# A change to a kernel

A Trainium2 kernel in raw Bass. Each change is traced through the code before it is run; then its result is given, and at the end why.

## The inputs

From the reference program:

~~~python
D_MODEL = 1024
BATCH = 1
SEQ = 256
DEPTH = 1
HEAD_DIM = 64
BRANCH_WIDTH = D_MODEL // 2
N_BRANCHES = 4
N_HEADS = BRANCH_WIDTH // HEAD_DIM
SSM_HEADS = N_HEADS
SSM_GROUPS = 2
SSM_STATE = 128
SSM_CONV = 4
SSM_CHUNK = 256
SSM_BC = SSM_GROUPS * SSM_STATE
SSM_CONV_DIM = BRANCH_WIDTH + 2 * SSM_BC
MOBA_BLOCK = 256
MOBA_TOPK = 3
MOBA_Q_CHUNK = 64
FOX_Q_BLOCK = 128
SWA_WINDOW = 128
SWA_KV_HEADS = 2
REL_BUCKETS = 32
REL_MAX_EXACT = REL_BUCKETS // 2
REL_MAX_DISTANCE = 1024
N_BIAS_HEADS = 2 * N_HEADS
D_FF = 256 * math.ceil(8 * D_MODEL / 3 / 256)
NORM_EPS = 1e-6
SPLIT_SIZES = (
    BRANCH_WIDTH,
    SSM_CONV_DIM,
    SSM_HEADS,
    3 * BRANCH_WIDTH,
    3 * BRANCH_WIDTH,
    N_HEADS,
    BRANCH_WIDTH,
    2 * SWA_KV_HEADS * HEAD_DIM,
    N_BRANCHES * D_MODEL,
)
D_IN_PROJ = sum(SPLIT_SIZES)
SPLIT_POINTS = [int(v) for v in np.cumsum(SPLIT_SIZES)[:-1]]
CHUNK = 64
Q_BLOCK = 128
N_MIX_HEADS = D_MODEL // HEAD_DIM
RWKV_DECAY_LORA = 64
def setup_inputs(seed=0):
    out = dict(first_inputs(seed))
    for name, value in second_inputs(seed + 1).items():
        if name != "x":
            out[name + "_2"] = value
    return out
def setup_inputs(seed=0):
    import zlib
    import numpy as np
    out = dict(_drawn_inputs(seed))
    spreads = {}
    factors = {'conv_b': 3.3,
     'sinks': 2.795,
     'rwkv_w2_2': 6.622,
     'rwkv_a0_2': 4.159,
     'rwkv_k_k_2': 118.866,
     'rwkv_k_a_2': 3.15,
     'rwkv_gn_g_2': 15.496,
     'rwkv_gn_b_2': 39.949,
     'mla_q_norm_g_2': 8.0,
     'mla_kv_norm_g_2': 8.0,
     'mla_q_qk_g_2': 8.0,
     'mla_k_qk_g_2': 8.0,
     'gdn_o_norm_g_2': 13.124,
     'ln_ffn_g_2': 3.564,
     'rwkv_r_k_2': 4.069}
    for name, (base, spread) in spreads.items():
        noise = np.random.default_rng([zlib.crc32(name.encode()), seed]).standard_normal(out[name].shape)
        drawn = base * np.exp(spread * noise) if base else spread * noise
        out[name] = jnp.asarray(drawn.astype(out[name].dtype))
    for name, factor in factors.items():
        out[name] = (out[name] * factor).astype(out[name].dtype)
    return out
~~~

## The kernel

This version passes the check below. Parts that the changes do not touch are left out, as marked.

~~~python
from contextlib import ExitStack
import concourse.bass as bass
from concourse import mybir
F32 = mybir.dt.float32
F32R = mybir.dt.float32r
I32 = mybir.dt.int32
ALU = mybir.AluOpType
ACT = mybir.ActivationFunctionType
AX_X = mybir.AxisListType.X
P = 128
S = 256
TT = S // P
D = 1024
KD = D // P
HD = 64
NH = 8
# ... lines 17 to 19 left out
NRING = 3
SLOT = 4096
# ... lines 22 to 27 left out
CHUNKS = [("in1", i, w) for i, w in enumerate([KD * 384] + [KD * 512] * 10)]
CHUNKS += [("gate", i, KD * 512) for i in range(8)]
CHUNKS += [("branch", i, 4 * D) for i in range(4)]
CHUNKS += [("out1", i, KD * 512) for i in range(2)]
CHUNKS += [("ffn1", i, KD * 512) for i in range(FF1_CHUNKS)]
CHUNKS += [("down1", i, min(4, FF1_KT - 4 * i) * D) for i in range((FF1_KT + 3) // 4)]
CHUNKS += [("in2", i, KD * {0: 416, 3: 396}.get(i, 512)) for i in range(7)]
CHUNKS += [("out2", i, KD * 512) for i in range(2)]
CHUNKS += [("ffn2", i, KD * 512) for i in range(FF2_CHUNKS)]
CHUNKS += [("down2", i, 4 * D) for i in range(FF2_KT // 4)]
CHUNK_AT = {(n, i): k for k, (n, i, _) in enumerate(CHUNKS)}
OFFSET = [0]
for _n, _i, _w in CHUNKS:
    OFFSET.append(OFFSET[-1] + P * _w)
JOBS = [("in1", i, j) for i in range(11) for j in range(2)]
JOBS += [("gate", i, j) for i in range(8) for j in range(2)]
# ... lines 44 to 49 left out
JOB_AT = {j: k for k, j in enumerate(JOBS)}
SPLIT_IN2 = 3
SPLIT = ("in1", "branch", "out1", "ffn1", "down1", "out2", "ffn2", "down2")
PIECE = 2048
# ... lines 54 to 59 stand in the diff
           ("q_norm", 2), ("kv_norm", 1), ("g_conv", 36), ("g_alog", 1), ("g_dtb", 1), ("o_norm", 1),
           ("q_qk", 96), ("k_qk", 96), ("w2a2", 384), ("g2", 384), ("uq", 768), ("ukv", 512),
           ("inv_freq", 16), ("strict", 128), ("incl", 128), ("levels", LEVELS * 128), ("blockones", 128), ("pair_rows", 384)]
CONSTS = [("ident", 128), ("causal", 256), ("ssd_mask", 384), ("mla_mask", 256), ("ones", 256)]
TABLES = [("onehot", 384), ("table_mask", 384)]
def columns(table):
    at, out = 0, {}
    for name, n in table:
        out[name] = (at, at + n)
        at += n
    return out, at
# ... lines 71 to 74 left out
UNITS = [(b, h) for b in (2, 0, 1, 3) for h in range(NH)]
# ... lines 76 to 78 left out
def weight_slots(kind, index):
    k = CHUNK_AT[kind, index]
    return k % NRING, k // NRING + 1
TOKEN_CHUNKS = [("in1", 5), ("in1", 9), ("in1", 10), ("out1", 0), ("out1", 1), ("out2", 0), ("out2", 1)]
def pieces_before(kind, index, j, counted):
    return sum(1 for p in PIECES[:PIECE_AT[kind, index, j] + 1] if p[0] in counted)
# ... lines 85 to 123 left out
FILL_AT = {name: k for k, (name, _) in enumerate(FILLS)}
# ... lines 125 to 129 left out
def build(nc, x, weights, params, params2, consts, tables, rel_bias, norm_final, positions, table_dram, out):
    with ExitStack() as ctx:
        def sb(name, shape, dt=F32):
            return ctx.enter_context(nc.sbuf_tensor(name, shape, dt))
        sems = {}
        def sem(name):
            if name not in sems:
                sems[name] = ctx.enter_context(nc.semaphore(name))
            return sems[name]
        places = {}
        def placed(name, shape):
            places[name] = (nc.sbuf_base + 31) // 32 * 32
# ... lines 142 to 148 stand in the diff
        PRM = sb("PRM", [P, NP1])
        CST = sb("CST", [P, NC])
# ... lines 151 to 157 stand in the diff
        one_minus_mu = sb("one_minus_mu", [P, 11])
        ARENA = placed("ARENA", [P, 26112])
        OVER_HT, OVER_HN = over("OVER_HT", "HT", 0, [KD, S]), over("OVER_HN", "HN", 0, [KD, S])
        FIRST_HIGH, FIRST_LOW = over("FIRST_HIGH", "BIAS", 0, [KD, S]), over("FIRST_LOW", "BIAS", KD * S, [KD, S])
        IN2_HIGH, IN2_LOW = over("IN2_HIGH", "ARENA", 11008, [KD, S]), over("IN2_LOW", "ARENA", 13056, [KD, S])
        W_HIGH = [[over(f"W_HIGH{b}{i}", "ARENA", at, [PIECE]) for i, at in enumerate(ats)]
                  for b, ats in enumerate(((10240, 14336), (0, 2048), (2816, 4864)))]
        W_LOW = [[over(f"W_LOW{b}{i}", "ARENA", at, [PIECE]) for i, at in enumerate(ats)]
                 for b, ats in enumerate(((12288, 24064), (4096, 6144), (6912, 8960)))]
        HID1_HIGH, HID1_LOW = over("HID1_HIGH", "ARENA", 0, [FF1_KT, S]), over("HID1_LOW", "ARENA", 16384, [FF1_KT, S])
        HID2_HIGH, HID2_LOW = over("HID2_HIGH", "ARENA", 8192, [FF2_KT, S]), over("HID2_LOW", "ARENA", 16384, [FF2_KT, S])
        def area(at, *shape):
            n = 1
            for v in shape:
                n *= v
            a = ARENA[:, at:at + n]
            if len(shape) == 2:
                a = a.rearrange("p (a b) -> p a b", a=shape[0])
            return a
# ... lines 177 to 179 left out
        P2 = BIAS[:, :, :].rearrange("p a b -> p (a b)")
# ... lines 181 to 183 left out
        def cst(name):
            a, b = CCOL[name]
            return CST[:, a:b]
        TBL = ARENA[:, 8192:8192 + NT]
# ... lines 188 to 190 left out
        ident = cst("ident")
        ones = cst("ones")
        GT = area(0, TT, 4 * D)
# ... lines 194 to 197 left out
        BQ1, BK1 = area(12288, 4, S), area(13312, 4, S)
        DQ1, DK1 = area(14336, 4, S), area(15360, S)
# ... lines 200 to 212 stand in the diff
        RZ = area(0, 11, S)
        LO, K3, V3, R3 = RZ[:, 0:2, :], RZ[:, 2:5, :], RZ[:, 5:8, :], RZ[:, 8:11, :]
# ... lines 215 to 222 left out
        AT, TM, TTM, PM = [area(15872 + 1536 * i, NM, P) for i in range(4)]
# ... lines 224 to 243 left out
        def job_bank(job):
            return BK[JOB_AT[job] % 4]
        def fill_arrived(eng, name):
            eng.wait_ge(sem("fills_written"), FILL_AT[name] + 1)
# ... lines 248 to 250 left out
        def wait_fill_out(eng, name):
            f = FILL_AT[name]
            eng.wait_ge(sem(f"fill_out{FILLS[f][1]}"), FILL_USES[f] + 1)
        def job_arrived(eng, job):
            eng.wait_ge(sem("jobs_written"), JOB_AT[job] + 1)
            return job_bank(job)
        def job_out(ins, job):
            ins.then_inc(sem(f"job_out{JOB_AT[job] % 4}"), 1)
        def wait_job_out(eng, job):
            j = JOB_AT[job]
            eng.wait_ge(sem(f"job_out{j % 4}"), j // 4 + 1)
        def piece_parts(k):
            kind = PIECES[k][0]
            rows = {"branch": 4, "down1": 2, "down2": 2}.get(kind, KD)
# ... lines 265 to 267 left out
        def piece_source(k):
            kind, i, j = PIECES[k]
            width = CHUNKS[CHUNK_AT[kind, i]][2]
            rows = {"branch": 4, "down1": width // D, "down2": width // D}.get(kind, KD)
            w = rings[weight_slots(kind, i)[0]][:, 0:width].rearrange("p (k n) -> p k n", k=rows)
# ... lines 273 to 276 left out
        def wait_piece_used(eng, k):
            kind, i, j = PIECES[k]
            if (kind, i) in TOKEN_CHUNKS and j == 0:
                eng.wait_ge(sem("first_halves"), TOKEN_CHUNKS.index((kind, i)) + 1)
            elif kind in ("ffn1", "ffn2", "in1", "in2"):
                eng.wait_ge(sem("jobs_written"), JOB_AT[kind, i, j] + 1)
            elif kind == "branch":
                eng.wait_ge(sem("jobs_written"), JOB_AT[kind, i, 2 * j + 1] + 1)
            elif kind in ("out1", "out2"):
                eng.wait_ge(sem("jobs_written"), JOB_AT[kind, i, 1] + 1)
            elif PIECES[k + 1:k + 2] and PIECES[k + 1][0] == kind:
# ... lines 288 to 293 stand in the diff
        NU = len(UNITS)
        block = ctx.enter_context(nc.Block())
        @block.sync
        def _(sp):
            for k, (kind, i, width) in enumerate(CHUNKS):
                if k >= NRING:
                    was, n = CHUNKS[k - NRING][0:2]
                    if (was, n, 0) in PIECE_AT:
                        sp.wait_ge(sem("pieces_split"), max(PIECE_AT[p] for p in PIECES if p[:2] == (was, n)) + 1)
                    else:
                        sp.wait_ge(sem("jobs_written"), max(JOB_AT[j] for j in JOBS if j[:2] == (was, n)) + 1)
                if k == 1:
                    sp.wait_ge(sem("consts_in"), 16 * 3)
                src = weights[OFFSET[k]:OFFSET[k + 1]].rearrange("(p n) -> p n", p=P)
                sp.dma_start(rings[k % NRING][:, 0:width], src).then_inc(sem(f"weights_in{k % NRING}"), 16)
            for b in range(4):
                wait_fill_out(sp, ("down2", b))
                tt, dc = divmod(b, 2)
# ... lines 312 to 315 left out
        NEGM, RSUM, RREC, ESINK = [STAT[:, 8 + 4 * i:12 + 4 * i].rearrange("p (u t) -> p u t", u=2) for i in range(4)]
# ... lines 317 to 326 left out
        def _(pe):
            state = {"fill": 0, "job": 0, "operand": None}
            def wait_operand(k):
                if state["operand"] is not None:
                    if k % 2 == 0:
                        wait_fill_out(pe, (*state["operand"], k // 2))
                    if k == KD - 1:
                        state["operand"] = None
            def open_fill(name):
                f = state["fill"]
# ... lines 337 to 341 left out
            def close_fill(ins):
                state["fill"] += 1
                ins.then_inc(sem("fills_written"), 1)
            def open_job(job):
                j = state["job"]
                assert JOBS[j] == job, (JOBS[j], job)
                if j >= 4:
                    pe.wait_ge(sem(f"job_out{j % 4}"), j // 4)
                return BK[j % 4]
            def close_job(ins):
                state["job"] += 1
                ins.then_inc(sem("jobs_written"), 1)
            def chunk(kind, i, k, n):
                slot, turn = weight_slots(kind, i)
                pe.wait_ge(sem(f"weights_in{slot}"), 16 * turn)
                return rings[slot][:, 0:k * n].rearrange("p (k n) -> p k n", k=k)
            def product_f(o, w, a, n=P):
# ... lines 359 to 369 stand in the diff
                for b in range(4):
                    banks.append(open_fill(("norm", n, b)))
                    state["fill"] += 1
# ... lines 373 to 381 left out
                state["operand"] = ("norm", n)
# ... lines 383 to 386 left out
            def product3(o, left, right, first=True, last=True):
                n = len(left[0])
                for k in range(n):
                    wait_operand(k)
                    for a, b in ((0, 0), (0, 1), (1, 0)):
                        ins = pe.matmul(o, left[a][k], right[b][k], start=(first and k == 0 and a + b == 0),
                                        stop=(last and k == n - 1 and a == 1))
                return ins
            def f_jobs_split(kind, i, high=OVER_HT, low=OVER_HN):
# ... lines 396 to 411 left out
            def t_jobs_split(kind, i, high, low, late=False):
                for j in range(2):
# ... lines 414 to 422 left out
                    for tt in range(TT):
# ... lines 424 to 433 left out
                        if j:
                            ins.then_inc(sem("jobs_written"), 1)
# ... lines 436 to 443 left out
            first = (FIRST_HIGH, FIRST_LOW)
# ... lines 445 to 480 left out
            def scores(u):
                br, h = ALL_UNITS[u]
                if u >= 2:
                    pe.wait_ge(sem("scores_read"), u - 1)
# ... lines 485 to 520 left out
            def values(u):
                br, h = ALL_UNITS[u]
                if br == 0:
# ... lines 524 to 528 left out
                V, a = {0: (XDT, h * HD), 1: (BV1, h * HD), 2: (CV1, h * HD), 3: (DV1, (h // 4) * HD),
                        4: (VM, h * HD)}[br]
                o = BK[7][:, (u % 2) * P:(u % 2 + 1) * P]
                pt = PT_[:, u % 2, :]
                pe.matmul(o[:, 0:HD], pt[:, 0:P], V[:, 0, a:a + HD], start=True, stop=True)
# ... lines 534 to 559 stand in the diff
                if i == 0:
                    pe.wait_ge(sem("ya_ready"), 2)
                    pe.wait_ge(sem("heads_done"), NU)
# ... lines 563 to 570 left out
            def branch_product(i):
                wait_fill_out(pe, ("y_T", i, 0))
                wait_fill_out(pe, ("y_T", i, 1))
                for dc in range(2):
                    w = split_piece("branch", i, dc)
                    for tt in range(TT):
                        o = open_job(("branch", i, 2 * dc + tt))
                        close_job(product3(o[:, :], [[part[:, k, tt * P:(tt + 1) * P] for k in range(4)]
                                                     for part in (YT_HIGH[i % 2], YT_LOW[i % 2])],
                                           [[part[:, k, :] for k in range(4)] for part in w]))
# ... lines 581 to 585 left out
            def down(kind, high, low, nk, ready, fills):
# ... lines 587 to 590 left out
                for c in range(nk // 2):
                    w = split_piece(kind, c // 2, c % 2)
                    for k in range(2):
                        t = 2 * c + k
                        ready(t)
                        for tt in range(TT):
                            for dc in range(2):
                                ins = product3(o[2 * tt + dc][:, :],
                                               [[part[:, t, tt * P:(tt + 1) * P]] for part in (high, low)],
                                               [[part[:, k, dc * 512:(dc + 1) * 512]] for part in w],
                                               first=(t == 0), last=(t == nk - 1))
# ... lines 602 to 628 left out
            close_job(ins)
            w = split_piece("in2", 0, 1)
            o = open_job(("in2", 0, 1))
            product3(o[:, 0:S], [[part[:, k, 0:P] for k in range(KD)] for part in w],
                     [[part[:, k, :] for k in range(KD)] for part in stream2])
            for tt in range(TT):
                ins = product3(o[:, S + tt * ROPE:S + (tt + 1) * ROPE],
                               [[part[:, k, tt * P:(tt + 1) * P] for k in range(KD)] for part in stream2],
                               [[part[:, k, P:P + ROPE] for k in range(KD)] for part in w])
            close_job(ins)
# ... lines 639 to 644 left out
            def head_sums(names, src, ready, count):
                pe.wait_ge(sem(ready), count)
                for o, t, last in tile_slots(names):
                    ins = pe.matmul(o, prm2("blockones", 0, P), src[:, t, :], start=True, stop=True)
                    if last:
# ... lines 650 to 652 left out
            o = open_fill(("mla_ss",))
            for t in range(2):
# ... lines 655 to 661 stand in the diff
                for j, t in enumerate(tiles):
                    ins = pe.matmul(o[:, j * S:(j + 1) * S], prm2("w2a2", t * P, P)[pb:pb + HD, :],
# ... lines 664 to 666 left out
            for o, t, last in tile_slots([("rw_g", 0), ("rw_g", 1)]):
                ins = pe.matmul(o, prm2("g2", t * P, P), LO[:, 1, :], start=True, stop=True)
                if last:
# ... lines 670 to 681 left out
            w = chunk("in2", 3, KD, 396)
            o = open_job(("in2", 3, 0))
            for t in range(2):
                ins = product_f(o[:, t * S:(t + 1) * S], w, t * P)
            close_job(ins)
            close_job(product_f(open_job(("in2", 3, 1))[:, 0:S], w, 2 * P))
# ... lines 688 to 716 left out
            pe.wait_ge(sem("heads_done"), NU + MH)
# ... lines 718 to 925 left out
            for b in range(4):
                pe.wait_ge(sem(f"fill_out{b}"), sum(bank == b for _, bank in FILLS))
# ... lines 928 to 948 left out
        def _(act):
# ... lines 950 to 957 left out
            def root(n, src, dst, ready, done):
                act.wait_ge(sem(ready), n)
                act.activation(dst, src, ACT.Sqrt).then_inc(sem(done), 1)
            def norm_stats(m):
# ... lines 962 to 976 left out
                if m != 2:
                    act.wait_ge(sem("rstd_ready"), m + 1)
                    act.activation(HN[:, 1, :], X[:, 1, :], ACT.Copy, scale=RSTD[:, 1:2]).then_inc(sem("hn1_ready"), 1)
            def split_high(k):
                if k >= len(PIECES):
                    return
                kind, i, _ = PIECES[k]
                slot, turn = weight_slots(kind, i)
                act.wait_ge(sem(f"weights_in{slot}"), 16 * turn)
                if k >= 2:
                    wait_piece_used(act, k - 2)
                act.activation(piece_parts(k)[0], piece_source(k), ACT.Copy).then_inc(sem("pieces_high"), 1)
            def norm_gains(n):
                gain = [prm("norm_mix", 0, 8), prm("norm_ffn", 0, 8), prm("ln_mix", 0, 8), prm("ln_ffn", 0, 8)][n]
                high = (FIRST_HIGH, OVER_HT, IN2_HIGH, OVER_HT)[n]
                for b in range(4):
                    o = fill_arrived(act, ("norm", n, b))
                    for j in range(2):
                        k = 2 * b + j
                        ins = act.activation(high[:, k, :], o[:, j * S:(j + 1) * S], ACT.Copy, scale=gain[:, k:k + 1])
                    ins.then_inc(sem("operand_high"), 1)
            def stage(job, reader):
                o = job_arrived(act, job)
                n = len(stage_readers)
                if n >= 2:
                    act.wait_ge(sem(stage_readers[n - 2][0]), stage_readers[n - 2][1])
                stage_readers.append(reader)
# ... lines 1004 to 1009 stand in the diff
                if n < 8 and half == 0:
                    split_high(2 * job[1] + job[2] + 2)
                o = stage(job, ("conv_sum", min(n + 2, 17))) if half == 0 else job_bank(job)
                if n >= 2:
                    act.wait_ge(sem("conv_done"), n - 1)
                src = o[:, half * S:(half + 1) * S]
                if n < 8:
                    ins = act.activation(ACC[:, n % 2, :], src, ACT.Identity, bias=bias, scale=w[3])
                else:
                    ins = act.activation(ACC[:, n % 2, :], src, ACT.Copy, scale=w[3])
                ins.then_inc(sem("conv_tap"), 1)
                if half and release:
                    act.wait_ge(sem("conv_tap"), n + 1)
                    act.sem_inc(sem(f"job_out{JOB_AT[job] % 4}"), 1)
            def conv_tanh(n):
                act.wait_ge(sem("conv_sum"), n + 1)
                act.activation(TH[:, n % 2, :], ACC[:, n % 2, :], ACT.Tanh).then_inc(sem("conv_tanh"), 1)
            def convs(first, last):
                for n in range(first, last):
                    conv_tap(n)
                    if n > first:
                        conv_tanh(n - 1)
                conv_tanh(last - 1)
            def take(job, dst, scale=1.0):
                o = job_arrived(act, job)
                job_out(act.activation(dst, o[:, :], ACT.Copy, scale=scale), job)
            def take_fill(name, dst, n, scale=1.0, rows=P):
                o = fill_arrived(act, name)
                fill_out(act.activation(dst, o[0:rows, 0:n], ACT.Copy, scale=scale), name)
# ... lines 1039 to 1053 left out
            act.activation(EALOG[0:NH, :], prm("a_log")[0:NH, :], ACT.Exp).then_inc(sem("a_ready"), 1)
# ... lines 1055 to 1059 left out
            for i, dst, scale in ((4, flat(CK1[:, 0:2, :]), 1.0), (5, CV1[:, 0, :], 1.0),
                                  (6, flat(DQ1[:, 0:2, :]), 0.125), (7, flat(BQ1[:, 0:2, :]), 0.125),
                                  (8, flat(BK1[:, 0:2, :]), 1.0), (9, BV1[:, 0, :], 1.0)):
                split_high(2 * i + 1)
# ... lines 1064 to 1069 stand in the diff
            def exps(u):
                br, h = ALL_UNITS[u]
                act.wait_ge(sem("scores_read"), u + 1)
# ... lines 1073 to 1079 left out
                if br == 0:
                    act.activation(p, s, ACT.Exp).then_inc(sem("probs_ready"), 1)
                    return
                if br == 3:
                    act.activation(ESINK[:, u % 2, :], NEGM[:, u % 2, :], ACT.Exp, bias=prm("sinks", h))
                for tt, (c0, c1) in enumerate(((0, P), (P, 384))):
                    ins = act.activation(p[:, c0:c1], s[:, c0:c1], ACT.Exp, bias=NEGM[:, u % 2, tt:tt + 1],
                                         scale=-1.0, accum_out=RSUM[:, u % 2, tt:tt + 1])
                ins.then_inc(sem("probs_ready"), 1)
            def take_probs_T(u):
                if ALL_UNITS[u][0] == 0:
                    return
                act.wait_ge(sem("probsT_written"), attention_units(u + 1))
# ... lines 1093 to 1098 stand in the diff
                    exps(u)
                if u >= 1:
                    take_probs_T(u - 1)
                if u == 18:
                    act.wait_ge(sem("ya_gated"), 1)
                    for tt in range(TT):
                        act.activation(SQ1[:, tt, :], YB[0][:, tt, :], ACT.Square,
                                       accum_out=SUMSQ[:, tt:tt + 1]).then_inc(sem("ya_sums"), 1)
                if u == 20:
                    root(1, MEANSQ, RMS, "ya_means", "ya_roots")
# ... lines 1109 to 1119 stand in the diff
                for b in range(2):
                    o = fill_arrived(act, ("y_T", i, b))
                    if i >= 2:
                        job_arrived(act, ("branch", i - 2, 3))
                    for j in range(2):
                        ins = act.activation(YT_HIGH[i % 2][:, 2 * b + j, :], o[:, j * S:(j + 1) * S], ACT.Copy,
                                             scale=prm("ssm_norm", 2 * b + j) if i == 0 else 1.0)
# ... lines 1127 to 1135 left out
            for b in range(4):
                o = fill_arrived(act, ("mix_T", b))
                act.activation(flat(OVER_HT[:, 2 * b:2 * b + 2, :]), o[:, :], ACT.Copy)\
# ... lines 1139 to 1145 left out
            for c in range(FF1_CHUNKS):
# ... lines 1147 to 1151 left out
                act.activation(SG[:, c % 2, :], o[:, :], ACT.Tanh, scale=0.5).then_inc(sem("ffn_tanh"), 1)
# ... lines 1153 to 1196 left out
            act.activation(LO[:, 1, :], LO[:, 1, :], ACT.Tanh, scale=0.5).then_inc(sem("lora_by_act"), 1)
# ... lines 1198 to 1216 left out
            act.activation(BETA, BETA, ACT.Tanh, scale=0.5).then_inc(sem("beta_tanh"), 1)
# ... lines 1218 to 1227 left out
            act.activation(E3[:, :, :], GM[:, :, :], ACT.Exp, scale=-1.0).then_inc(sem("decay_exp"), 1)
# ... lines 1229 to 1235 left out
            act.activation(GGT[:, 0, :], o[:, S:2 * S], ACT.Tanh, scale=0.5).then_inc(sem("gg_tanh"), 1)
            o = job_arrived(act, ("in2", 6, 1))
            act.activation(flat(GGT[:, 1:3, :]), o[:, :], ACT.Tanh, scale=0.5).then_inc(sem("gg_tanh"), 1)
# ... lines 1239 to 1275 left out
            act.activation(OVER_HN[:, 0:5, :], YT2[:, 0:5, :], ACT.Copy).then_inc(sem("y2_high"), 1)
# ... lines 1277 to 1281 left out
            for t in range(3):
                act.wait_ge(sem("y2_ready"), 2 + t)
                act.activation(OVER_HN[:, 5 + t, :], YT2[:, 5 + t, :], ACT.Copy).then_inc(sem("y2_high"), 1)
# ... lines 1285 to 1306 left out
        def _(dve):
# ... lines 1308 to 1333 left out
            def split_low(k):
# ... lines 1335 to 1337 left out
                high, low = piece_parts(k)
                dve.tensor_tensor(low, piece_source(k), high.bitcast(F32), ALU.subtract)\
                    .then_inc(sem("pieces_split"), 1)
            def norm_gains(n):
                gain = [prm("norm_mix", 0, 8), prm("norm_ffn", 0, 8), prm("ln_mix", 0, 8), prm("ln_ffn", 0, 8)][n]
                high, low = {0: (FIRST_HIGH, FIRST_LOW), 2: (IN2_HIGH, IN2_LOW)}.get(n, (OVER_HT, OVER_HN))
# ... lines 1344 to 1363 left out
            def conv_taps(n):
                job, half, _ = conv_tile(n)
                w, _ = conv_weights(n)
# ... lines 1367 to 1415 left out
            dve.tensor_scalar(DECAY, SPX[:, 0:S], EALOG[0:NH, :], -1.0, ALU.mult, ALU.mult).then_inc(sem("dt_ready"), 1)
            dve.wait_ge(sem("dt_ready"), 1)
            dve.tensor_tensor_scan(ACUM, ones[0:NH, :], DECAY, 0.0, ALU.mult, ALU.add)
            dve.tensor_tensor_scan(FCUM, ones[0:NH, :], SPX[:, S:2 * S], 0.0, ALU.mult, ALU.subtract)\
# ... lines 1420 to 1422 left out
            fill_out(dve.tensor_copy(DTT, o[:, 0:TT * NH]), ("dt_T",))
# ... lines 1424 to 1427 left out
            for tt in range(TT):
                o = fill_arrived(dve, ("xs_T", tt))
                src = o[:, :].rearrange("p (h w) -> p h w", h=NH)
                dst = [t[:, tt, :].rearrange("p (h w) -> p h w", h=NH) for t in (XDT, YB[0])]
                dve.tensor_tensor(dst[0], src, bc(DTT[:, tt * NH:(tt + 1) * NH].unsqueeze(2), [P, NH, HD]), ALU.mult)
                fill_out(dve.tensor_tensor(dst[1], src, bc(prm("d_skip", 0, NH).unsqueeze(2), [P, NH, HD]), ALU.mult),
                         ("xs_T", tt))
            for i, dst, scale in ((4, flat(CK1[:, 2:4, :]), 1.0), (5, CV1[:, 1, :], 1.0),
                                  (6, flat(DQ1[:, 2:4, :]), 0.125), (7, flat(BQ1[:, 2:4, :]), 0.125),
                                  (8, flat(BK1[:, 2:4, :]), 1.0), (9, BV1[:, 1, :], 1.0)):
# ... lines 1438 to 1443 stand in the diff
                job_out(dve.scalar_tensor_tensor(out=SILZ[:, tt, :], in0=SILZ[:, tt, :], scalar=1.0, in1=o[:, :],
                                                 op0=ALU.add, op1=ALU.mult), ("in1", 10, tt))
            def bias_scores(u):
                br, h = ALL_UNITS[u]
                dve.wait_ge(sem("scores_written"), u + 1)
                if u >= 2:
                    dve.wait_ge(sem("probs_ready"), u - 1)
                o, s = BK[4 + u % 2], SB_[:, u % 2, :]
# ... lines 1452 to 1458 stand in the diff
                dve.tensor_tensor_reduce(s[:, P:384], o[:, P:384], m, -1.0, init, ALU.add, ALU.min,
                                         NEGM[:, u % 2, 1:2]).then_inc(sem("scores_read"), 1)
            def finish_head(u):
                br, h = ALL_UNITS[u]
                dve.wait_ge(sem("heads_written"), u + 1)
                o = BK[7][:, (u % 2) * P:(u % 2 + 1) * P].rearrange("p (t w) -> p t w", t=TT)
                y = (YM if br == 4 else YB[br])[:, :, h * HD:(h + 1) * HD]
                if br == 0:
                    dve.tensor_tensor(y, o, y, ALU.add).then_inc(sem("heads_done"), 1)
                    return
                if br == 3:
# ... lines 1470 to 1473 left out
            def normalise_ssd(u):
# ... lines 1475 to 1477 left out
                                             op1=ALU.mult).then_inc(sem("ya_gated"), 1)
                elif u == 19:
                    dve.wait_ge(sem("ya_sums"), 2)
                    dve.tensor_scalar(MEANSQ, SUMSQ, 1.0 / BW, EPS, ALU.mult, ALU.add).then_inc(sem("ya_means"), 1)
                elif u == 21:
                    dve.wait_ge(sem("ya_roots"), 1)
                    link(dve.reciprocal(RSTD, RMS))
                    for tt in range(TT):
# ... lines 1486 to 1495 stand in the diff
                    normalise_ssd(u)
                if u == 27:
                    split_low(PIECE_AT["branch", 0, 0])
            def take_y_T(i):
                for b in range(2):
                    o = fill_arrived(dve, ("y_T", i, b))
                    dve.wait_ge(sem("y_high"), 2 * i + b + 1)
                    for j in range(2):
                        k = 2 * b + j
                        ins = dve.scalar_tensor_tensor(out=YT_LOW[i % 2][:, k, :], in0=o[:, j * S:(j + 1) * S],
                                                       scalar=prm("ssm_norm", k) if i == 0 else 1.0,
                                                       in1=YT_HIGH[i % 2][:, k, :].bitcast(F32),
                                                       op0=ALU.mult, op1=ALU.subtract)
# ... lines 1509 to 1512 left out
            for i in range(4):
                for j in range(4):
                    dc, tt = divmod(j, 2)
                    job = ("branch", i, j)
                    if tt and (i, dc) != (3, 1):
                        split_low(PIECE_AT["branch", i, dc] + 2)
                    o = job_arrived(dve, job)
                    g = GT[:, tt, i * D + dc * 512:i * D + (dc + 1) * 512]
# ... lines 1521 to 1559 left out
            for c in range(FF1_CHUNKS):
# ... lines 1561 to 1571 left out
                dve.sem_inc(sem(f"job_out{JOB_AT['ffn1', c, 1] % 4}"), 1)
# ... lines 1573 to 1653 left out
            dve.tensor_tensor(E3[:, :, :], GM[:, :, :], LW[:, :, :], ALU.subtract).then_inc(sem("decay_sums"), 1)
# ... lines 1655 to 1768 left out
            def delta_rule_part(lv):
# ... lines 1770 to 1794 left out
                else:
                    for name, a, b in ((("beta", 0), 0, 2), (("beta", 1), 2, 3)):
                        o = fill_arrived(dve, name)
                        src = o[:, 0:(b - a) * S]
# ... lines 1799 to 1806 left out
            def start_inverse(groups=range(3)):
                for g in groups:
                    tt, at = TTM[:, 4 * g:4 * g + 4, :], AT[:, 4 * g:4 * g + 4, :]
# ... lines 1810 to 1861 left out
            def subtract_state(name, rhs):
                for par in range(2):
                    o = fill_arrived(dve, (name, par))
                    r = rhs[:, 1, :].rearrange("p (t q w) -> p q t w", q=2, w=HD)[:, par]
                    src = o[:, 0:3 * HD].rearrange("p (t w) -> p t w", t=3)
# ... lines 1867 to 1923 left out
            def hidden2_low(q):
                hidden_low(HID2_HIGH, HID2_LOW, slice(2 * q, 2 * q + 2), HF2[:, q % 2, :], FF1_CHUNKS + q)
            for q in range(2 * FF2_CHUNKS):
                c, j = divmod(q, 2)
# ... lines 1928 to 1937 left out
        @block.gpsimd
        def _(pool):
# ... lines 1940 to 1954 stand in the diff
                if br == 0:
                    pool.wait_ge(sem("probs_ready"), u + 1)
# ... lines 1957 to 1962 stand in the diff
                    n = 4 * i + j - 4
                    wait_job_out(pool, ("branch", i, j))
# ... lines 1965 to 1968 left out
            for b in range(4):
                wait_fill_out(pool, ("norm", 2, b))
            pool.tensor_tensor(HT[:, :, :], IN2_HIGH[:, :, :].bitcast(F32), IN2_LOW[:, :, :].bitcast(F32), ALU.add)\
                .then_inc(sem("stream_by_pool"), 1)
# ... lines 1973 to 1982 left out
            pool.wait_ge(sem("heads_done"), NU + MH)
# ... lines 1984 to 1987 left out
def kernel(**inputs):
# ... lines 1989 to 2012 left out
        "gate": lambda i: k_tiles(splits["gate"][:, i * 512:(i + 1) * 512]),
# ... lines 2014 to 2022 left out
    weights = np.concatenate([per_chunk[n](i) for n, i, _ in CHUNKS])
# ... lines 2024 to 2027 left out
    def rows(v, at=0):
# ... lines 2029 to 2068 left out
    after = np.where(key >= t, 0.0, NEG)
# ... lines 2070 to 2089 left out
~~~

## The check

Each version is built for the chip and then run in the instruction-level simulator with its race detector on. The run must end, and the outputs must be finite and agree with the reference within bounds. A version can fail by a data race, a semaphore race, a deadlock, NaN or inf, wrong values, a read of memory that it has not written, or a refusal by the build. The simulator fills memory that was never written with NaN and refuses most reads of bytes that still belong to an earlier tile.

## Change 1, to the kernel above

~~~diff
--- before.py
+++ after.py
@@ -54,6 +54,9 @@
 PIECES = [(n, i, j) for n, i, w in CHUNKS if n in SPLIT or (n == "in2" and i < SPLIT_IN2)
           for j in range(-(-w // PIECE))]
 PIECE_AT = {p: k for k, p in enumerate(PIECES)}
+GATE_PIECE = 2 * 512
+GATE_PIECES = [(i, j) for i in range(8) for j in range(4)]
+BIAS_LOADS = [(0, 8, 0, 0), (8, 4, 0, 20), (12, 4, 4, 24)]
 PARAMS = [("norm_mix", 8), ("norm_ffn", 8), ("ln_mix", 8), ("ln_ffn", 8), ("conv_w", 32), ("conv_b", 8),
           ("ssm_norm", 4), ("dt_bias", 1), ("a_log", 1), ("forget_bias", 1), ("sinks", 8), ("d_skip", 8)]
 PARAMS2 = [("mu", 11), ("w0", 3), ("a0", 3), ("k_k", 3), ("k_a", 3), ("r_k", 3), ("gn_g", 3), ("gn_b", 3),
@@ -142,7 +145,8 @@
             return sb(name, shape)
         def over(name, place, at, shape):
             return nc.alloc_sbuf_tensor_at(name, [P] + shape, F32R, offset=places[place] + 4 * at)
-        rings = [sb(f"weights{i}", [P, SLOT]) for i in range(NRING)]
+        rings = [placed(f"weights{i}", [P, SLOT]) for i in range(NRING)]
+        RING_LOW = [over(f"RING_LOW{i}", f"weights{i}", 0, [SLOT]) for i in range(NRING)]
         X = sb("X", [P, TT, D])
         HN = placed("HN", [P, TT, D])
         HT = placed("HT", [P, KD, S])
@@ -151,7 +155,7 @@
         NF = sb("NF", [P, D])
         RELB = sb("RELB", [32, 2 * NH])
         POS = sb("POS", [P, TT], I32)
-        BIAS = placed("BIAS", [P, 2 * NH, S])
+        BIAS = placed("BIAS", [P, 16, S])
         STAT = sb("STAT", [P, 64])
         SM8 = sb("SM8", [NH, 1792])
         negident = sb("negident", [P, P])
@@ -200,13 +204,15 @@
         CV1, BV1, DV1 = area(15616, TT, BW), area(16640, TT, BW), area(17664, TT, P)
         YB = [HN[:, 0, :].rearrange("p (t w) -> p t w", t=TT)] + [area(17920 + 1024 * i, TT, BW) for i in range(3)]
         SILZ = HN[:, 1, :].rearrange("p (t w) -> p t w", t=TT)
+        HEAD_BIAS = HT
+        GATE_HIGH = [over(f"GATE_HIGH{i}", "ARENA", 8192 + GATE_PIECE * i, [2, 512]) for i in range(2)]
         CB = area(20992, 2, 384)
         XDT = area(21760, TT, BW)
         SB_, PB_, PT_ = area(22784, 2, 384), area(23552, 2, 384), area(24320, 2, 384)
         YT_HIGH = [over(f"YT_HIGH{i}", "ARENA", at, [4, S]) for i, at in enumerate((8192, 9216))]
         YT_LOW = [over(f"YT_LOW{i}", "ARENA", at, [4, S]) for i, at in enumerate((16384, 22016))]
         TMP = area(20992, 2, 512)
-        SQ1 = area(8192, 2, 512)
+        SQ1 = area(10240, 2, 512)
         SQA, SQB = area(0, 2, D), area(8192, 2, D)
         STG = area(22784, 2, 512)
         ACC, TH = area(25088, 2, S), area(25600, 2, S)
@@ -288,6 +294,18 @@
                 eng.wait_ge(sem(kind + "_pieces_read"), pieces_before(kind, i, j, (kind,)))
             else:
                 eng.wait_ge(sem("fills_written"), FILL_AT[kind, 3] + 1)
+        def gate_parts(p):
+            i, j = GATE_PIECES[p]
+            slot = weight_slots("gate", i)[0]
+            cut = slice(j * GATE_PIECE, (j + 1) * GATE_PIECE)
+            low = RING_LOW[slot][:, cut].rearrange("p (k n) -> p k n", k=2)
+            return GATE_HIGH[p % 2][:, :, :], low, rings[slot][:, cut].rearrange("p (k n) -> p k n", k=2)
+        def wait_gate_piece_used(eng, p):
+            i, j = GATE_PIECES[p]
+            if j == 3:
+                eng.wait_ge(sem("jobs_written"), JOB_AT["gate", i, 1] + 1)
+            else:
+                eng.wait_ge(sem("gate_pieces_read"), 3 * i + j + 1)
         def attention_units(n):
             return sum(1 for b, _ in ALL_UNITS[:n] if b != 0)
         ALL_UNITS = UNITS + [(4, h) for h in range(MH)]
@@ -359,11 +377,6 @@
                 for k in range(KD):
                     wait_operand(k)
                     ins = pe.matmul(o, w[:, k, a:a + n], HT[:, k, :], start=(k == 0), stop=(k == KD - 1))
-                return ins
-            def product_t(o, w, tt, a, n, ks=range(KD)):
-                for k in ks:
-                    ins = pe.matmul(o, HT[:, k, tt * P:(tt + 1) * P], w[:, k, a:a + n],
-                                    start=(k == 0), stop=(k == KD - 1))
                 return ins
             def norm_transposes(n):
                 banks = []
@@ -534,26 +547,35 @@
                 pe.matmul(o[:, HD:2 * HD], pt[:, P:2 * P], V[:, 0, a:a + HD], start=True, stop=False)
                 pe.matmul(o[:, HD:2 * HD], pt[:, 2 * P:3 * P], V[:, 1, a:a + HD], start=False, stop=True)\
                     .then_inc(sem("heads_written"), 1)
-            for i in range(5, 11):
+            def gate_piece(p):
+                i, j = GATE_PIECES[p]
+                pe.wait_ge(sem("gate_split"), p + 1)
+                w = gate_parts(p)[0:2]
+                for tt in range(TT):
+                    if j == 0:
+                        o = open_job(("gate", i, tt))
+                        state["job"] += (1 if tt == 0 else -1)
+                    else:
+                        o = job_bank(("gate", i, tt))
+                    ins = product3(o[:, :], [[part[:, k, tt * P:(tt + 1) * P] for k in (2 * j, 2 * j + 1)] for part in first],
+                                   [[part[:, k, :] for k in range(2)] for part in w], first=(j == 0), last=(j == 3))
+                    if j == 3:
+                        close_job(ins)
+                if j < 3:
+                    ins.then_inc(sem("gate_pieces_read"), 1)
+            for i in range(3, 10):
                 wait_job_out(pe, ("in1", i, 0))
                 wait_job_out(pe, ("in1", i, 1))
             for name in (("xs_T", 0), ("xs_T", 1), ("cb", 0), ("cb", 1)):
                 wait_fill_out(pe, name)
             pe.wait_ge(sem("rows_ready"), 1)
-            pe.wait_ge(sem("stream_by_pool"), 1)
             for u in range(NU + 1):
                 if u < NU:
                     scores(u)
                 if u >= 1:
                     probs_T(u - 1)
                 if u < NU:
-                    g, half = divmod(u, 2)
-                    i, tt = divmod(g, 2)
-                    w = chunk("gate", i, KD, 512)
-                    o = open_job(("gate", i, tt)) if half == 0 else job_bank(("gate", i, tt))
-                    ins = product_t(o[:, :], w, tt, 0, 512, range(4 * half, 4 * half + 4))
-                    if half:
-                        close_job(ins)
+                    gate_piece(u)
                 if u >= 1:
                     values(u - 1)
             def branch_T(i):
@@ -655,7 +677,7 @@
                 pe.matmul(o[:, 0:S], ones[:, 0:P], SQM[:, t, :], start=(t == 0), stop=(t == 1))
             close_fill(pe.matmul(o[:, S:2 * S], ones[:, 0:P], SQM[:, 2, :], start=True, stop=True))
             f_jobs_split("in2", 2, *stream2)
-            pe.wait_ge(sem("stream_by_pool"), 2)
+            pe.wait_ge(sem("stream_by_pool"), 1)
             pe.wait_ge(sem("lora_by_act"), 1)
             for n, (pb, tiles) in enumerate(((0, (0, 1)), (0, (2,)), (HD, (0, 1)), (HD, (2,)))):
                 o = open_fill(("lora", n))
@@ -1004,6 +1026,15 @@
                 act.activation(STG[:, n % 2, :], o[:, :], ACT.Copy)
                 return o
             stage_readers = []
+            def gate_high(p):
+                if p >= len(GATE_PIECES):
+                    return
+                slot, turn = weight_slots("gate", GATE_PIECES[p][0])
+                act.wait_ge(sem(f"weights_in{slot}"), 16 * turn)
+                if p >= 2:
+                    wait_gate_piece_used(act, p - 2)
+                high, _, src = gate_parts(p)
+                act.activation(high, src, ACT.Copy).then_inc(sem("gate_high"), 1)
             def conv_tap(n, release=True):
                 job, half, _ = conv_tile(n)
                 w, bias = conv_weights(n)
@@ -1064,6 +1095,7 @@
                 split_high(2 * i + 2)
                 take(("in1", i, 0), dst, scale)
             split_high(21)
+            gate_high(0)
             for tt in range(TT):
                 o = job_arrived(act, ("in1", 10, tt))
                 act.activation(SILZ[:, tt, :], o[:, :], ACT.Tanh, scale=0.5).then_inc(sem("z_tanh"), 1)
@@ -1093,6 +1125,9 @@
                 if u >= 2:
                     act.wait_ge(sem("heads_written"), u - 1)
                 act.activation(PT_[:, u % 2, :], BK[6][:, 0:384], ACT.Copy).then_inc(sem("probsT_by_act"), 1)
+            def take_gate(i, tt):
+                o = job_arrived(act, ("gate", i, tt))
+                job_out(act.activation(GT[:, tt, i * 512:(i + 1) * 512], o[:, :], ACT.Tanh, scale=0.5), ("gate", i, tt))
             act.wait_ge(sem("table_stored"), 16)
             for u in range(NU + 1):
                 if u < NU:
@@ -1109,11 +1144,11 @@
                 if u == 26:
                     act.wait_ge(sem("heads_done"), 24)
                     split_high(PIECE_AT["branch", 0, 0])
-                if u < NU and u % 2:
-                    i, tt = divmod(u // 2, 2)
-                    o = job_arrived(act, ("gate", i, tt))
-                    job_out(act.activation(GT[:, tt, i * 512:(i + 1) * 512], o[:, :], ACT.Tanh, scale=0.5),
-                            ("gate", i, tt))
+                gate_high(u + 1)
+                i, tt = divmod(u - 4, 4)
+                if u >= 4 and tt < TT:
+                    take_gate(i, tt)
+            take_gate(7, 1)
             act.dma_start(P2[:, 0:NP2], params2).then_inc(sem("params2_in"), 16)
             act.wait_ge(sem("heads_done"), NU)
             def take_y_T(i):
@@ -1438,6 +1473,13 @@
                 split_low(2 * i + 2)
                 split_low(2 * i + 3)
                 take(("in1", i, 1), dst, scale)
+            def gate_low(p):
+                if p >= len(GATE_PIECES):
+                    return
+                dve.wait_ge(sem("gate_high"), p + 1)
+                high, low, src = gate_parts(p)
+                dve.tensor_tensor(low, src, high.bitcast(F32), ALU.subtract).then_inc(sem("gate_split"), 1)
+            gate_low(0)
             for tt in range(TT):
                 dve.wait_ge(sem("z_tanh"), tt + 1)
                 o = job_bank(("in1", 10, tt))
@@ -1452,7 +1494,7 @@
                 if br == 0:
                     dve.tensor_tensor(s, o[:, 0:384], cst("ssd_mask"), ALU.add).then_inc(sem("scores_read"), 1)
                     return
-                m = {1: BIAS[:, h, :], 2: cst("causal"), 3: BIAS[:, NH + h, :], 4: cst("mla_mask")}[br]
+                m = {1: HEAD_BIAS[:, h, :], 2: cst("causal"), 3: HEAD_BIAS[:, h, :], 4: cst("mla_mask")}[br]
                 init = NSINK[:, h:h + 1] if br == 3 else 3e38
                 dve.tensor_tensor_reduce(s[:, 0:P], o[:, 0:P], m[:, P:S], -1.0, init, ALU.add, ALU.min,
                                          NEGM[:, u % 2, 0:1])
@@ -1486,10 +1528,11 @@
                         dve.tensor_scalar(YB[0][:, tt, :], YB[0][:, tt, :], RSTD[:, tt:tt + 1], None, ALU.mult)\
                             .then_inc(sem("ya_ready"), 1)
             for u in range(NU + 1):
-                if u == 16:
-                    dve.wait_ge(sem("bias_in"), 16)
+                if u in (16, 24, 28):
+                    dve.wait_ge(sem(f"bias_in{(16, 24, 28).index(u)}"), 16)
                 if u < NU:
                     bias_scores(u)
+                gate_low(u + 1)
                 if u >= 1:
                     finish_head(u - 1)
                 if u >= 17:
@@ -1940,15 +1983,14 @@
             wait_fill_out(pool, ("table",))
             pool.dma_start(table_dram, PT_[0:2 * NH, 0, :].unsqueeze(1).to_broadcast([2 * NH, P, 384])).then_inc(sem("table_stored"), 16)
             pool.wait_ge(sem("table_stored"), 16)
-            for b in range(4):
-                wait_fill_out(pool, ("norm", 0, b))
-            pool.tensor_tensor(HT[:, :, :], FIRST_HIGH[:, :, :].bitcast(F32), FIRST_LOW[:, :, :].bitcast(F32), ALU.add)\
-                .then_inc(sem("stream_by_pool"), 1)
-            pool.wait_ge(sem("stream_by_pool"), 1)
-            job_arrived(pool, ("in1", 10, 1))
-            diagonal = bass.AP(tensor=table_dram.tensor, offset=table_dram.offset + P - 1,
-                               ap=[[383, P], [P * 384, 2 * NH], [1, S]])
-            pool.dma_start(BIAS[:, :, :], diagonal).then_inc(sem("bias_in"), 16)
+            def load_bias(n):
+                row, heads, at, used = BIAS_LOADS[n]
+                if used:
+                    pool.wait_ge(sem("scores_read"), used)
+                diagonal = bass.AP(tensor=table_dram.tensor, offset=table_dram.offset + row * P * 384 + P - 1,
+                                   ap=[[383, P], [P * 384, heads], [1, S]])
+                pool.dma_start(HEAD_BIAS[:, at:at + heads, :], diagonal).then_inc(sem(f"bias_in{n}"), 16)
+            load_bias(0)
             wait_fill_out(pool, ("cb", 0))
             wait_fill_out(pool, ("cb", 1))
             for u, (br, h) in enumerate(UNITS):
@@ -1957,6 +1999,8 @@
                     pool.wait_ge(sem("heads_written"), u - 1)
                     pool.tensor_tensor(PT_[:, u % 2, :], PB_[:, u % 2, :], CB[:, h // 4, :], ALU.mult)\
                         .then_inc(sem("mix_by_pool"), 1)
+            load_bias(1)
+            load_bias(2)
             for i in range(1, 4):
                 for j in range(4):
                     dc, tt = divmod(j, 2)
~~~

### Trace

1. The hunks in order.
- Constants: `GATE_PIECE`=1024, 32 `GATE_PIECES`, three `BIAS_LOADS`.
- Rings become `placed`, with F32R aliases `RING_LOW`; `BIAS` keeps its 16×256.
- `HEAD_BIAS = HT`; `GATE_HIGH` at ARENA 8192 and 9216; `SQ1` moves from 8192 to 10240.
- `gate_parts`, `wait_gate_piece_used`: semaphores `gate_pieces_read`, `jobs_written`.
- PE: `product_t` removed; `gate_piece`; pre-loop waits on in1 3..9 instead of 5..10; `stream_by_pool` wait dropped, the later one becomes 1.
- ACT: `gate_high`, `take_gate`, final `take_gate(7, 1)`.
- DVE: `gate_low`, `bias_in0..2`, mask from `HEAD_BIAS`.
- Pool: first HT sum removed, three bias loads.

2. Piece indices. A gate chunk is 8 rows of 512, so cut j covers columns 1024j..1024j+1023, which are rows 2j and 2j+1. The PE pairs them with `for k in (2 * j, 2 * j + 1)` of `first`. Piece 0: chunk 11 (11 in1 chunks precede), slot 2, turn 4. Piece 31: gate 7, chunk 18, slot 0, turn 7, columns 3072..4095. All lie inside SLOT=4096. `over` receives shape [4096] at the recorded base, so no bytes are added.

3. Operands. ACT writes F32R `GATE_HIGH` from an fp32 ring. DVE computes `low = src - high.bitcast(F32)` with low on the same bytes as src. Does in-place subtraction corrupt itself? Each output element has its own input address, and the Trainium skill's VectorE page gives fp32 `tensor_tensor` only the 1× mode, so there is no second port writing a distant half. All operands are SBUF, and the start quadrants are equal. The matmul then takes F32R on both sides, each written under its F32R name.

4. Job bookkeeping. JOBS index of gate (i,tt) is 22+2i+tt. For j=0, tt=0: `open_job` sees state 22, then +1; tt=1 sees 23, then −1, back to 22. At j=3 two `close_job` calls take it to 24. Piece 4 opens 24 and 25, banks 0 and 1, waiting `job_out` ≥ 6, the in1 10 jobs 20 and 21 that DVE releases before its loop. Piece 8 opens 26, bank 2, needing `job_out2` ≥ 6, which is job 22. The open groups sit in two distinct banks, and `first=(j == 0)` sets start once per bank, so no start clears the other's bits, and later pieces accumulate.

5. Release of outputs. `divmod(u - 4, 4)`: u=4 gives (0,0), u=5 (0,1), u=6,7 skipped, u=8 (1,0), u=32 (7,0); (7,1) follows the loop. Sixteen jobs are taken once each, in order. Job 22 is out at ACT u=4, before PE reaches piece 8. GT lies at 0..8191, clear of `GATE_HIGH`.

6. High buffer reuse. `gate_high(p)` waits for piece p−2. p=2 waits `gate_pieces_read` ≥ 1; p=5 (p−2=3) waits `jobs_written` ≥ 24; p=6 (piece 4, i=1, j=0) waits 3·1+0+1=4. PE increments three per chunk, after the tt=1 product. The Trainium skill states that matmuls complete in program order, so both token tiles are finished. DVE's read of the buffer precedes PE through `gate_split`. This closes.

7. Ring reuse. Chunk 14 (gate 3, slot 2) waits for gate 0 through `max(JOB_AT...)+1` = 24, because gate is absent from PIECE_AT. ACT read, DVE write, PE read and `jobs_written` form one chain before the DMA. Chunk 19 (branch 0) waits for gate 5, whose last piece is 23; ACT asks for it at u=26. No circular demand there.

8. Can the loop lock? At u, PE runs scores(u), probs_T(u−1), gate_piece(u), values(u−1). gate_piece(u) needs DVE's `gate_low(u)` from DVE trip u−1, which needs `gate_high(u)` from ACT trip u−1. ACT trip u−1 needs `scores_read` u (DVE, before its gate_low), probs_T(u−2) (PE trip u−1, before gate_piece(u−1)) and piece u−2. All are earlier. Piece 0 is prepared by ACT and DVE before their in1 10 work, and its only input is chunk 11, freed by the split of in1 8. That closes too.

9. The extra ACT waits inside the loop. At u=18 ACT waits `ya_gated` before `gate_high(19)`, and DVE trip 18 waits for that piece before `normalise_ssd(18)`. If the increment belonged to trip 18 this would hang. The branch heading is left out. normalise starts at `u >= 17`, which allows the increment at 17. At u=20 ACT waits `ya_means`, set at DVE trip 19; `ya_sums` at DVE 19 comes from ACT 18; `heads_done` 24 at ACT 26 comes from DVE trip 24. Those three close.

10. Bias in HT. UNITS order gives br 1 at u=16..23 and br 3 at u=24..31. Load 1 overwrites heads 0..3 after `scores_read` ≥ 20, i.e. units 16..19 read. Load 2 overwrites heads 4..7 after 24. DVE waits `bias_in1` at 24 and `bias_in2` at 28. Source rows 8 and 12 match the old `NH + h`. Each load has its own semaphore, so no load's partial completions can fill another's count. Pool's br 0 loop ends before it needs `scores_read` 20, and no cycle forms.

11. Is HT free at load 0? The stream now stays in `FIRST_HIGH/LOW` inside BIAS, and norm 0 writes only those. HT's next printed writer is `OVER_HT` at mix_T, after all heads. Any earlier scratch use of HT is not printed.

12. Lifetime of FIRST. It must last to piece 31. The old bias DMA into BIAS is gone; the next writer is P2's DMA on ACT, issued after `take_gate(7, 1)`, which waits for the last gate job. That closes it.

13. ARENA 8192..10239 when `gate_high(0)` runs. The names at lines 194 to 197 are left out; the old `SQ1` at 8192 was written only at u=18, so that alone proves little. If the SSM conv tiles lie there, are they dead? ACT has passed job (in1,9,0), index 18. PE opened 17 only after `job_out` of 13, taken by DVE after both xs_T fills. So the transposes had read their source. Buffer 1 is written at ACT u=0 after scores, after PE's cb waits. If instead a br 2 operand lay there it would fail, but nothing printed says so.

14. `SQ1` at 10240..11263 is written at u=18, after `scores_read` ≥ 19, and `W_HIGH[0][0]` at 10240 follows at u=26, behind ACT's u=20 wait for `ya_means`, which DVE sets after its wait for `ya_sums`. `YT_HIGH` at 8192 follows `take_gate(7, 1)`. Both are ordered.

15. Dropped waits. In1 3..9 still brings all four `job_out` counts to 5, covering jobs up to 19. Jobs 20, 21 feed only SILZ, which PE does not use in the loop, and their banks are guarded by step 4. `stream_by_pool` now has one increment, seen against the wait of 1. Any other user of it or of `product_t` is not printed.

16. Forecast. The printed chains close with matching counts. The riskiest access is the first write of `GATE_HIGH` over ARENA 8192, closed for xs by DVE's `fill_arrived(dve, ("xs_T", tt))` ahead of its takes; unseen layout lines and the `ya_gated` trip leave the remaining doubt. A pass is expected.

Verdict before the run: it passes the check (chance of passing: 80 in 100).

### Result

The version passed the check. It also gave the right result on a Trainium2 chip.

## Why change 1 passed

A near version failed with a data race:

~~~text
RaceCondition: Single-core race (core 0)
WRITE(ARENA) without proper synchronization with prior op READ(GATE_HIGH0_74) which is PE instruction #1479, but this WRITE is only synchronized with PE instructions through #1470.
Prior Instruction I-1877 :  PE Matmult out=[dt.float32@bank3_set:[[512, 128], [1, 512]]] in=[dt.float32r@GATE_HIGH0_74_set:[[1024, 128], [1, 512]], dt.float32r@FIRST_LOW_55_set+1152:[[2048, 128], [1, 128]]] start_tensor_calc=False stop_tensor_calc=False tile_size=(128, 128) tile_position=(0, 0) 
[cut]
~~~

From that version to this one:

~~~diff
--- before.py
+++ after.py
@@ -213,5 +213,5 @@
         YT_LOW = [over(f"YT_LOW{i}", "ARENA", at, [4, S]) for i, at in enumerate((16384, 22016))]
         TMP = area(20992, 2, 512)
-        SQ1 = area(8192, 2, 512)
+        SQ1 = area(10240, 2, 512)
         SQA, SQB = area(0, 2, D), area(8192, 2, D)
         STG = area(22784, 2, 512)
~~~

The easiest place to break is ARENA 8192..9215, which `GATE_HIGH0` now holds for even gate pieces. At ACT's u = 18, `act.activation(SQ1[:, tt, :], ...)` runs before `gate_high(19)`. Piece 18 was copied into `GATE_HIGH0` in trip 17, and the last gate piece ACT had waited for was 16. Nothing printed orders that write after PE's reading of piece 18.

`SQ1 = area(10240, 2, 512)` keeps it safe: it covers 10240..11263, while the two high buffers end at 10239.

The near version's only difference is `SQ1 = area(8192, 2, 512)`, exactly `GATE_HIGH0`. Its message names a PE matmul reading `GATE_HIGH0_74` with `FIRST_LOW_55_set+1152` into bank3. Since 1152 = 4·256 + 128, this is k = 4, tt = 1, so j = 2. Bank 3 with tt = 1 needs 23 + 2i ≡ 3 (mod 4), so i is even; i = 4 gives piece 18. The message names only the write's tensor, ARENA; since the two versions differ only in where SQ1 lies, the write is SQ1's, and its only printed write is the square at u = 18.

The rule comes from the code and the message: a write over a buffer that another engine reads needs a wait covering its last read, or bytes of its own. The passing run on the chip agrees.

The trace in hindsight. Step 14 comes nearest the decisive place: it gives "`SQ1` at 10240..11263" but orders it only by `scores_read` and against `W_HIGH[0][0]`. It never says that the old place, 8192..9215, would have coincided with `GATE_HIGH0` while piece 18 was still being read. Step 16 instead calls the first write over 8192 the riskiest, so the reasons close the ring, bias and job-bank risks but not this one. Steps 9, 11, 13 and 15 rested on left-out lines; the pass settles the `ya_gated` trip and the earlier use of ARENA 8192 and HT, as far as these runs show.

To carry over. When a change places a new ring buffer inside a shared arena, list every other name over those columns and check, for each write in the same loop, that its engine has waited for the reader of the piece held there at that trip.
